# A change to a kernel

A Trainium2 kernel in Tile. Each change is traced through the code before it is run; then its result is given, and at the end why.

## The inputs

From the reference program:

~~~python
D_MODEL = 1024
BATCH = 1
SEQ = 512
DEPTH = 1
HEAD_DIM = 64
SSD_HEADS = 16
SSD_GROUPS = 2
SSD_STATE = 128
SSD_CONV = 4
SSD_CHUNK = 128
SSD_WIDTH = SSD_HEADS * HEAD_DIM
SSD_BC_WIDTH = SSD_GROUPS * SSD_STATE
SSD_XBC_WIDTH = SSD_WIDTH + 2 * SSD_BC_WIDTH
FOX_HEADS = 16
FOX_WIDTH = FOX_HEADS * HEAD_DIM
Q_BLOCK = 128
MIX_WIDTH = SSD_WIDTH + FOX_WIDTH
D_FF = 2816
FFN_CONV = 3
NORM_EPS = 1e-6
Z_END = SSD_WIDTH
XBC_END = Z_END + SSD_XBC_WIDTH
DT_END = XBC_END + SSD_HEADS
Q_END = DT_END + FOX_WIDTH
K_END = Q_END + FOX_WIDTH
V_END = K_END + FOX_WIDTH
IN_COLS = V_END + FOX_HEADS
kernel_name = 'hybrid_ssd_fox_convffn_layer'
_drawn_inputs = setup_inputs
def setup_inputs(seed: int = 0) -> dict:
    key = jax.random.key(seed)
    ks = jax.random.split(key, 20)
    L = DEPTH
    def nrm(k, shape, scale):
        return jax.random.normal(k, shape, jnp.float32) * scale
    def gain(k, n):
        return 1.0 + 0.02 * jax.random.normal(k, (L, n), jnp.float32)
    dt = jnp.exp(jax.random.uniform(ks[5], (L, SSD_HEADS), jnp.float32, math.log(1e-3), math.log(1e-1)))
    dt_bias = dt + jnp.log(-jnp.expm1(-dt))
    return {
        'x': nrm(ks[0], (BATCH, SEQ, D_MODEL), 1.0),
        'norm_mix_w': gain(ks[1], D_MODEL),
        'w_in': nrm(ks[2], (L, D_MODEL, IN_COLS), D_MODEL ** -0.5),
        'ssd_conv_w': nrm(ks[3], (L, SSD_CONV, SSD_XBC_WIDTH), SSD_CONV ** -0.5),
        'ssd_conv_b': nrm(ks[4], (L, SSD_XBC_WIDTH), 0.02),
        'ssd_dt_bias': dt_bias,
        'ssd_a_log': jnp.log(jax.random.uniform(ks[6], (L, SSD_HEADS), jnp.float32, 1.0, 16.0)),
        'ssd_d': 1.0 + 0.1 * jax.random.normal(ks[7], (L, SSD_HEADS), jnp.float32),
        'ssd_norm_w': gain(ks[8], SSD_WIDTH),
        'fox_f_bias': jax.random.uniform(ks[9], (L, FOX_HEADS), jnp.float32, 2.0, 5.0),
        'fox_q_norm_w': gain(ks[10], HEAD_DIM),
        'fox_k_norm_w': gain(ks[11], HEAD_DIM),
        'w_out': nrm(ks[12], (L, MIX_WIDTH, D_MODEL), MIX_WIDTH ** -0.5),
        'norm_ffn_w': gain(ks[13], D_MODEL),
        'w_up': nrm(ks[14], (L, D_MODEL, 2 * D_FF), D_MODEL ** -0.5),
        'ffn_conv_w': nrm(ks[15], (L, FFN_CONV, 2 * D_FF), FFN_CONV ** -0.5),
        'ffn_conv_b': nrm(ks[16], (L, 2 * D_FF), 0.02),
        'w_down': nrm(ks[17], (L, D_FF, D_MODEL), D_FF ** -0.5),
    }
def setup_inputs(seed=0):
    import zlib
    import numpy as np
    out = dict(_drawn_inputs(seed))
    spreads = {}
    factors = {'norm_mix_w': 2.676,
     'ssd_conv_b': 3.407,
     'ssd_norm_w': 4.867,
     'fox_q_norm_w': 8.0,
     'fox_k_norm_w': 8.0,
     'norm_ffn_w': 4.27,
     'ffn_conv_b': 4.466,
     'ssd_d': 22.612}
    for name, (base, spread) in spreads.items():
        noise = np.random.default_rng([zlib.crc32(name.encode()), seed]).standard_normal(out[name].shape)
        drawn = base * np.exp(spread * noise) if base else spread * noise
        out[name] = jnp.asarray(drawn.astype(out[name].dtype))
    for name, factor in factors.items():
        out[name] = (out[name] * factor).astype(out[name].dtype)
    return out
~~~

## The kernel

This version passes the check below.

~~~python
from contextlib import ExitStack
import concourse.bass as bass
import concourse.tile as tile
from concourse import mybir
from concourse._compat import with_exitstack
from concourse.masks import make_identity
F32 = mybir.dt.float32
F32R = mybir.dt.float32r
AF = mybir.ActivationFunctionType
ALU = mybir.AluOpType
AX = mybir.AxisListType
PSUM = bass.MemoryType.PSUM
P = 128
SEQ = 512
D = 1024
NK = D // P
NTB = SEQ // P
EPS = 1e-6
NEG = -1e30
SSD_HEADS = 16
GROUPS = 2
HPG = SSD_HEADS // GROUPS
FOX_GROUPS = 4
FOX_HPG = 4
HD = 64
D_FF = 2816
NFF = D_FF // P
C_MIX, C_FFN, C_SCW, C_SCB, C_FCW, C_FCB, C_QW, C_KW, C_END = 0, 8, 16, 64, 76, 208, 252, 253, 254
@with_exitstack
def tile_hybrid_layer(
    ctx: ExitStack,
    tc: tile.TileContext,
    x: bass.AP,
    xT: bass.AP,
    wdtf: bass.AP,
    wz: bass.AP,
    wxbc: bass.AP,
    wqkv: bass.AP,
    wout: bass.AP,
    wup: bass.AP,
    wdown: bass.AP,
    pcol: bass.AP,
    p48: bass.AP,
    ssd_norm_w: bass.AP,
    ssd_d: bass.AP,
    out: bass.AP,
):
    nc = tc.nc
    act, dve, pool, pe = nc.scalar, nc.vector, nc.gpsimd, nc.tensor
    cp = ctx.enter_context(tc.tile_pool(name="cp", bufs=1))
    wp = ctx.enter_context(tc.tile_pool(name="wp", bufs=2))
    pg = ctx.enter_context(tc.tile_pool(name="pg", bufs=4, space=PSUM))
    pm = ctx.enter_context(tc.tile_pool(name="pm", bufs=3, space=PSUM))
    po = ctx.enter_context(tc.tile_pool(name="po", bufs=1, space=PSUM))
    dp = ctx.enter_context(tc.tile_pool(name="dp", bufs=1, space=bass.MemoryType.DRAM))
    cs_d = dp.tile([32, SEQ], F32, tag="cs_d", name="cs_d")
    def raw(ap):
        return ap.bitcast(F32)
    def load_split(src, cols=1024, sub=None):
        r = wp.tile([P, cols], F32, tag="wraw", name="wraw", bufs=3)
        nc.sync.dma_start(r, src)
        h = wp.tile([P, cols], F32R, tag="wh", name="wh")
        l = wp.tile([P, cols], F32R, tag="wl", name="wl")
        act.copy(h, r)
        (sub or dve).tensor_tensor(out=l, in0=r, in1=raw(h), op=ALU.subtract)
        return h, l
    def mm3(o, ah, al, bh, bl, start, stop, grouped=True):
        kw = {} if grouped else {"skip_group_check": True}
        pe.matmul(o, ah, bh, start=start, stop=False, **kw)
        pe.matmul(o, ah, bl, start=False, stop=False, **kw)
        pe.matmul(o, al, bh, start=False, stop=stop, **kw)
    def bank(name="g"):
        return pg.tile([P, 512], F32, tag="g", name=name)
    def mbank(name="m"):
        return pm.tile([P, 512], F32, tag="m", name=name)
    def rsqrt(dst, src, scale, shape):
        dve.tensor_scalar(out=dst, in0=src, scalar1=scale, scalar2=EPS, op0=ALU.mult, op1=ALU.add)
        pool.tensor_tensor(out=dst, in0=dst, in1=mhalf[:, 0 : shape], op=ALU.pow)
    pc = cp.tile([P, C_END], F32, tag="pc", name="pc")
    nc.sync.dma_start(pc, pcol)
    ident = cp.tile([P, P], F32, tag="ident", name="ident")
    make_identity(nc, ident)
    ones = cp.tile([P, P], F32, tag="ones", name="ones")
    dve.memset(ones, 1.0)
    mhalf = cp.tile([P, 16], F32, tag="mhalf", name="mhalf")
    dve.memset(mhalf, -0.5)
    qw8 = cp.tile([P, 1], F32, tag="qw8", name="qw8")
    dve.tensor_scalar(out=qw8, in0=pc[:, C_QW : C_QW + 1], scalar1=HD**-0.5, scalar2=None, op0=ALU.mult)
    kw = pc[:, C_KW : C_KW + 1]
    half_w = cp.tile([P, C_FCW], F32, tag="half_w", name="half_w")
    dve.tensor_scalar(out=half_w, in0=pc[:, 0:C_FCW], scalar1=0.5, scalar2=None, op0=ALU.mult)
    x2 = cp.tile([P, NTB, D], F32, tag="x2", name="x2")
    def token_scale(rr, bc, junk_pool, junk_tag, junk_bufs):
        ss = cp.tile([P, NTB], F32, tag="ss", name="ss")
        for tb in range(NTB):
            junk = junk_pool.tile([P, D], F32, tag=junk_tag, name="junk", bufs=junk_bufs)
            act.activation(junk, x2[:, tb, :], AF.Square, accum_out=ss[:, tb : tb + 1])
        rsqrt(rr, ss, 1.0 / D, NTB)
        ps = mbank("rbc")
        for tb in range(NTB):
            dg = cp.tile([P, P], F32, tag="diag", name="diag", bufs=2)
            dve.tensor_scalar(out=dg, in0=ident, scalar1=rr[:, tb : tb + 1], scalar2=None, op0=ALU.mult)
            pe.matmul(ps[:, tb * P : (tb + 1) * P], ones, dg, start=True, stop=True)
        act.copy(bc, ps)
    actx = ExitStack()
    pa = actx.enter_context(tc.tile_pool(name="pa", bufs=1))
    xh = pa.tile([P, NK, SEQ], F32R, tag="xh", name="xh")
    xl = pa.tile([P, NK, SEQ], F32R, tag="xl", name="xl")
    R = pa.tile([P, SEQ], F32, tag="R", name="R")
    r = cp.tile([P, NTB], F32, tag="r", name="r")
    rhalf = cp.tile([P, NTB], F32, tag="rhalf", name="rhalf")
    dsk = pa.tile([P, SSD_HEADS], F32, tag="dsk", name="dsk")
    tokS = pa.tile([P, NTB, 2, 48], F32, tag="tokS", name="tokS")
    nacs = pa.tile([P, NTB, SSD_HEADS], F32, tag="nacs", name="nacs")
    eacs = pa.tile([P, NTB, SSD_HEADS], F32, tag="eacs", name="eacs")
    px_ctx = ExitStack()
    px = px_ctx.enter_context(tc.tile_pool(name="px", bufs=4))
    first = None
    for u in range(NK // 2):
        xr = px.tile([P, 2, SEQ], F32, tag="xr", name="xr")
        nc.sync.dma_start(xr.rearrange("p a b -> p (a b)"), xT[u])
        if first is None:
            first = load_split(wxbc[8])
        for j in range(2):
            k = 2 * u + j
            w = pc[:, C_MIX + k : C_MIX + k + 1]
            act.activation(xh[:, k, :], xr[:, j, :], AF.Copy, scale=w)
            dve.scalar_tensor_tensor(
                out=xl[:, k, :], in0=xr[:, j, :], scalar=w, in1=raw(xh[:, k, :]), op0=ALU.mult, op1=ALU.subtract
            )
    def feature_tile(src, m=P):
        h, l = src if isinstance(src, tuple) else load_split(src, NK * m, sub=pool)
        o = bank()
        for k in range(NK):
            mm3(
                o[:m, :], h[:, k * m : (k + 1) * m], l[:, k * m : (k + 1) * m], xh[:, k, :], xl[:, k, :],
                k == 0, k == NK - 1,
            )
        return o
    b0 = feature_tile(first)
    second = load_split(wxbc[10])
    nc.sync.dma_start(x2, x.rearrange("(t p) d -> p t d", p=P))
    token_scale(r, R, px, "xr", 4)
    dve.tensor_scalar(out=rhalf, in0=r, scalar1=0.5, scalar2=None, op0=ALU.mult)
    px_ctx.close()
    def out_proj(pairs, m, halves=(0, 1)):
        for half in halves:
            tiles = [bank("po") for _ in range(NTB)]
            for n, pair in enumerate(pairs):
                h, l = load_split(wout[pair, half], sub=pool)
                for j in range(2):
                    k = 2 * n + j
                    for tb in range(NTB):
                        s = slice(tb * P, (tb + 1) * P)
                        mm3(
                            tiles[tb], m[k][0][:, s], m[k][1][:, s], h[:, j * 512 : (j + 1) * 512],
                            l[:, j * 512 : (j + 1) * 512], k == 0, k == 2 * len(pairs) - 1,
                        )
            for tb in range(NTB):
                dst = x2[:, tb, half * 512 : (half + 1) * 512]
                dve.tensor_add(dst, tiles[tb], dst)
    pss_ctx = ExitStack()
    pss = pss_ctx.enter_context(tc.tile_pool(name="pss", bufs=1, reuse_waits="tile"))
    def tmp(tag, name):
        return pss.tile([P, 512], F32, tag=tag, name=name, bufs=4 if tag == "t" else 2)
    def dt_f():
        pdt = feature_tile(wdtf, 48)
        v48 = cp.tile([48, 2], F32, tag="v48", name="v48")
        nc.sync.dma_start(v48, p48)
        sgn = cp.tile([48, 1], F32, tag="sgn", name="sgn")
        dve.memset(sgn, -1.0)
        dve.memset(sgn[0:32], 1.0)
        sb = cp.tile([48, 1], F32, tag="sb", name="sb")
        dve.tensor_mul(sb, sgn, v48[:, 0:1])
        mv = cp.tile([48, 1], F32, tag="mv", name="mv")
        dve.memset(mv, -1.0)
        act.activation(mv[0:32], v48[0:32, 1:2], AF.Exp)
        dve.tensor_scalar(out=mv[0:32], in0=mv[0:32], scalar1=-1.0, scalar2=None, op0=ALU.mult)
        def pdtile(name):
            tags = {"u": "y", "e": "y", "den": "yt", "q": "yt", "ser": "xdt", "ad": "state", "cs": "xdt"}
            return tmp(tags[name], name)[:48, :]
        u = pdtile("u")
        e = pdtile("e")
        dve.tensor_mul(u, pdt[:48, :], R[:48, :])
        dve.tensor_scalar(out=u, in0=u, scalar1=sgn, scalar2=sb, op0=ALU.mult, op1=ALU.add)
        dve.scalar_tensor_tensor(out=e, in0=u, scalar=-1.0, in1=u, op0=ALU.mult, op1=ALU.min)
        act.activation(e, e, AF.Exp)
        den = pdtile("den")
        dve.tensor_scalar(out=den, in0=e, scalar1=2.0, scalar2=None, op0=ALU.add)
        dve.reciprocal(den, den)
        dve.tensor_mul(e, e, den)
        q = pdtile("q")
        dve.tensor_mul(q, e, e)
        ser = pdtile("ser")
        dve.tensor_scalar(out=ser, in0=q, scalar1=1.0 / 17, scalar2=None, op0=ALU.mult)
        for n in (15, 13, 11, 9, 7, 5, 3):
            dve.scalar_tensor_tensor(out=ser, in0=ser, scalar=1.0 / n, in1=q, op0=ALU.add, op1=ALU.mult)
        dve.scalar_tensor_tensor(out=ser, in0=ser, scalar=1.0, in1=e, op0=ALU.add, op1=ALU.mult)
        dve.tensor_scalar(out=u, in0=u, scalar1=0.0, scalar2=None, op0=ALU.max)
        dve.scalar_tensor_tensor(out=ser, in0=ser, scalar=2.0, in1=u, op0=ALU.mult, op1=ALU.add)
        ad = pdtile("ad")
        dve.tensor_scalar(out=ad, in0=ser, scalar1=mv, scalar2=None, op0=ALU.mult)
        cs = pdtile("cs")
        for c in range(NTB):
            s = slice(c * P, (c + 1) * P)
            for rows, init in ((slice(0, 32), 0.0), (slice(32, 48), cs[32:48, c * P - 1 : c * P] if c else 0.0)):
                dve.tensor_tensor_scan(
                    out=cs[rows, s], data0=ones[rows, :], data1=ad[rows, s], initial=init, op0=ALU.mult, op1=ALU.add
                )
        nc.sync.dma_start(cs_d[0:16, :], cs[0:16, :])
        nc.sync.dma_start(cs_d[16:32, :], cs[32:48, :])
        pt = mbank("pt48")
        for c in range(NTB):
            for j, t in enumerate((ser, cs)):
                o = (c * 2 + j) * 48
                pe.transpose(pt[:, o : o + 48], t[:, c * P : (c + 1) * P], ident[:48, :48])
        dve.tensor_copy(tokS.rearrange("p a b c -> p (a b c)"), pt[:, 0 : NTB * 96])
        dve.tensor_scalar(out=nacs, in0=tokS[:, :, 1, 0:16], scalar1=-1.0, scalar2=None, op0=ALU.mult)
        act.activation(eacs, tokS[:, :, 1, 0:16], AF.Exp)
        nc.sync.dma_start(dsk, ssd_d[0:1, :].to_broadcast([P, SSD_HEADS]))
    def ssd_proj(g):
        x_tok = [pss.tile([P, 512], F32, tag="x_tok", name="x_tok", bufs=7) for _ in range(NTB)]
        bT = pss.tile([P, SEQ], F32, tag="bT", name="bT", bufs=2)
        cT = pss.tile([P, SEQ], F32, tag="cT", name="cT", bufs=2)
        b_tok = pss.tile([P, NTB, P], F32, tag="b_tok", name="b_tok", bufs=2)
        gz = [pss.tile([P, 512], F32, tag="gz", name="gz", bufs=6) for _ in range(NTB)]
        for j in [8 + g, 10 + g] + list(range(4 * g, 4 * g + 4)):
            o = b0 if j == 8 else feature_tile(second if j == 10 else wxbc[j])
            xp = tmp("t", "xp")
            dve.tensor_mul(xp, o, R)
            dst = bT if j in (8, 9) else cT if j > 9 else tmp("t", "xs")
            cw = C_SCW + 4 * j
            act.activation(
                dst, xp, AF.Identity, scale=half_w[:, cw + 3 : cw + 4], bias=half_w[:, C_SCB + j : C_SCB + j + 1]
            )
            for s in range(1, 4):
                dve.scalar_tensor_tensor(
                    out=dst[:, s:], in0=xp[:, : SEQ - s], scalar=half_w[:, cw + 3 - s : cw + 4 - s], in1=dst[:, s:],
                    op0=ALU.mult, op1=ALU.add,
                )
            act.activation(xp, dst, AF.Tanh)
            dve.scalar_tensor_tensor(out=dst, in0=xp, scalar=1.0, in1=dst, op0=ALU.add, op1=ALU.mult)
            if j == 10:
                dt_f()
            if j < 10:
                t = mbank("xT")
                for c in range(NTB):
                    pe.transpose(t[:, c * P : (c + 1) * P], dst[:, c * P : (c + 1) * P], ident)
                tv = t.rearrange("p (c f) -> p c f", c=NTB)
                if j < 8:
                    jj = j - 4 * g
                    for c in range(NTB):
                        act.copy(x_tok[c][:, jj * P : (jj + 1) * P], tv[:, c, :])
                else:
                    act.copy(b_tok, tv)
        tiles = [bank("pz") for _ in range(NTB)]
        for kk in range(4):
            h, l = load_split(wz[g, kk], sub=pool)
            for j in range(2):
                k = 2 * kk + j
                for tb in range(NTB):
                    s = slice(tb * P, (tb + 1) * P)
                    mm3(
                        tiles[tb], xh[:, k, s], xl[:, k, s], h[:, j * 512 : (j + 1) * 512],
                        l[:, j * 512 : (j + 1) * 512], k == 0, k == NK - 1,
                    )
        for tb in range(NTB):
            th = tmp("t", "th")
            act.activation(gz[tb], tiles[tb], AF.Copy, scale=rhalf[:, tb : tb + 1])
            act.activation(th, tiles[tb], AF.Tanh, scale=rhalf[:, tb : tb + 1])
            dve.scalar_tensor_tensor(
                out=gz[tb], in0=th, scalar=1.0, in1=gz[tb], op0=ALU.add, op1=ALU.mult
            )
        return x_tok, bT, cT, b_tok, gz
    def heads(ap):
        return ap.rearrange("p (h d) -> p h d", h=HPG)
    def per_head(ap):
        return ap[:, :, None].broadcast_to([P, HPG, HD])
    def ssd_scan(g, x_tok, bT, cT, b_tok, gz):
        mh = pa.tile([P, 4, SEQ], F32R, tag="msh", name="msh")
        ml = pa.tile([P, 4, SEQ], F32R, tag="msl", name="msl")
        hs = slice(g * HPG, (g + 1) * HPG)
        nwb = pss.tile([P, 512], F32, tag="nwb", name="nwb")
        nc.sync.dma_start(nwb, ssd_norm_w[0:1, g * 512 : (g + 1) * 512].to_broadcast([P, 512]))
        state = None
        for c in range(NTB):
            s = slice(c * P, (c + 1) * P)
            sc = pss.tile([P, HPG, P], F32, tag="sc", name="sc", bufs=2)
            nc.sync.dma_start(sc, cs_d[None, hs, s].to_broadcast([P, HPG, P]))
            last = sc[:, :, P - 1]
            xdt = pss.tile([P, 512], F32, tag="xdt", name="xdt", bufs=2)
            pool.tensor_tensor(out=heads(xdt), in0=heads(x_tok[c]), in1=per_head(tokS[:, c, 0, hs]), op=ALU.mult)
            if c < NTB - 1:
                dte = pss.tile([P, 2, HPG], F32, tag="dte", name="dte", bufs=2)
                dve.tensor_sub(dte[:, 0, :], last, tokS[:, c, 1, hs])
                dve.tensor_copy(dte[:, 1, :], last)
                act.activation(dte, dte, AF.Exp)
            pool.affine_select(
                out=sc, in_=sc, pattern=[[0, HPG], [1, P]], compare_op=ALU.is_ge, fill=NEG, base=0,
                channel_multiplier=-1,
            )
            for h in range(HPG):
                act.activation(sc[:, h, :], sc[:, h, :], AF.Exp, bias=nacs[:, c, g * HPG + h : g * HPG + h + 1])
            cb = mbank("cb")
            pe.matmul(cb[:, :P], bT[:, s], cT[:, s], start=True, stop=True)
            dve.tensor_mul(sc, sc, cb[:, None, :P].broadcast_to([P, HPG, P]))
            yd = mbank("yd")
            for h in range(HPG):
                pe.matmul(yd[:, h * HD : (h + 1) * HD], sc[:, h, :], xdt[:, h * HD : (h + 1) * HD], start=True, stop=True)
            y = tmp("y", "y")
            pool.tensor_tensor(out=heads(y), in0=heads(x_tok[c]), in1=per_head(dsk[:, hs]), op=ALU.mult)
            dve.tensor_add(y, yd, y)
            if c > 0:
                yo = mbank("yo")
                pe.matmul(yo, cT[:, s], state, start=True, stop=True)
                t = tmp("yt", "yt")
                dve.tensor_mul(heads(t), heads(yo), per_head(eacs[:, c, hs]))
                dve.tensor_add(y, y, t)
            if c < NTB - 1:
                dve.tensor_mul(heads(xdt), heads(xdt), per_head(dte[:, 0, :]))
                st = mbank("st")
                pe.matmul(st, b_tok[:, c, :], xdt, start=True, stop=True)
                new = pss.tile([P, 512], F32, tag="state", name="state", bufs=2)
                if state is None:
                    dve.tensor_copy(new, st)
                else:
                    pool.tensor_tensor(out=heads(new), in0=heads(state), in1=per_head(dte[:, 1, :]), op=ALU.mult)
                    dve.tensor_add(new, st, new)
                state = new
            dve.tensor_mul(y, y, gz[c])
            ss = pss.tile([P, 1], F32, tag="ss", name="ss", bufs=2)
            t = tmp("yt", "yt")
            act.activation(t, y, AF.Square, accum_out=ss)
            rsqrt(ss, ss, 1.0 / 512, 1)
            dve.scalar_tensor_tensor(
                out=y, in0=y, scalar=ss, in1=nwb, op0=ALU.mult, op1=ALU.mult
            )
            tp = mbank("yT")
            for j in range(4):
                pe.transpose(tp[:, j * P : (j + 1) * P], y[:, j * P : (j + 1) * P], ident)
            tv = tp.rearrange("p (j f) -> p j f", j=4)
            act.copy(mh[:, :, s], tv)
            dve.tensor_sub(ml[:, :, s], tv, raw(mh[:, :, s]))
        return [(mh[:, j, :], ml[:, j, :]) for j in range(4)]
    pq_ctx = ExitStack()
    def qkv(gi):
        toks = []
        for t in range(3):
            tiles = [bank("pq") for _ in range(2)]
            for kh in range(2):
                h, l = load_split(wqkv[gi, t, kh], sub=pool)
                for j in range(4):
                    k = 4 * kh + j
                    for tb in range(NTB):
                        s = slice(tb * P, (tb + 1) * P)
                        o = tiles[tb // 2][:, (tb % 2) * 256 : (tb % 2 + 1) * 256]
                        mm3(
                            o, xh[:, k, s], xl[:, k, s], h[:, j * 256 : (j + 1) * 256], l[:, j * 256 : (j + 1) * 256],
                            k == 0 and tb % 2 == 0, k == NK - 1, grouped=False,
                        )
            if t < 2:
                tok = pa.tile([P, NTB, 256], F32, tag="tok", name="tok", bufs=4)
                ms = pa.tile([P, 16], F32, tag="ms", name="ms", bufs=2)
                for tb in range(NTB):
                    o = tiles[tb // 2][:, (tb % 2) * 256 : (tb % 2 + 1) * 256]
                    act.activation(tok[:, tb, :], o, AF.Copy, scale=r[:, tb : tb + 1])
                    sq = pa.tile([P, 256], F32, tag="sq", name="sq", bufs=2)
                    act.activation(sq, o, AF.Square, scale=r[:, tb : tb + 1])
                    dve.tensor_reduce(
                        out=ms[:, tb * 4 : tb * 4 + 4], in_=sq.rearrange("p (a b) -> p a b", b=HD), op=ALU.add, axis=AX.X
                    )
                rsqrt(ms, ms, 1.0 / HD, 16)
                tv = tok.rearrange("p t (h d) -> p (t h) d", d=HD)
                dve.tensor_mul(tv, tv, ms[:, :, None].broadcast_to([P, 16, HD]))
                toks.append(tok)
            else:
                v = pa.tile([P, NTB, FOX_HPG, 2 * HD], F32R, tag="v", name="v", bufs=2)
                for tb in range(NTB):
                    o = tiles[tb // 2][:, (tb % 2) * 256 : (tb % 2 + 1) * 256].rearrange("p (h d) -> p h d", d=HD)
                    act.activation(v[:, tb, :, 0:HD], o, AF.Copy, scale=r[:, tb : tb + 1])
                    dve.scalar_tensor_tensor(
                        out=v[:, tb, :, HD:], in0=o, scalar=r[:, tb : tb + 1], in1=raw(v[:, tb, :, 0:HD]),
                        op0=ALU.mult, op1=ALU.subtract,
                    )
        return toks[0], toks[1], v
    def fox(pf, gi, tq, tk, v):
        outs = []
        lo, hi = slice(0, HD), slice(HD, P)
        for pr in range(2):
            qs = [pf.tile([P, SEQ], F32R, tag="qs", name="qs", bufs=3) for _ in range(2)]
            ks = [pf.tile([P, 2, SEQ], F32R, tag="ks", name="ks", bufs=3) for _ in range(2)]
            for tok, w in ((tq, qw8), (tk, kw)):
                t = mbank("qkT")
                for tb in range(NTB):
                    pe.transpose(t[:, tb * P : (tb + 1) * P], tok[:, tb, pr * P : (pr + 1) * P], ident)
                for hd, (own, other) in enumerate(((lo, hi), (hi, lo))):
                    if tok is tq:
                        dsts = ((qs[hd][own, :], qs[hd][other, :]),)
                        h = qs[hd][own, :]
                        act.activation(h, t[own, :], AF.Copy, scale=w[own])
                        dve.scalar_tensor_tensor(
                            out=qs[hd][other, :], in0=t[own, :], scalar=w[own], in1=raw(h), op0=ALU.mult, op1=ALU.subtract
                        )
                    else:
                        h = ks[hd][own, 0, :]
                        act.activation(h, t[own, :], AF.Copy, scale=w[own])
                        dve.scalar_tensor_tensor(
                            out=ks[hd][own, 1, :], in0=t[own, :], scalar=w[own], in1=raw(h), op0=ALU.mult, op1=ALU.subtract
                        )
                        nc.sync.dma_start(raw(ks[hd][other, :, :]), raw(ks[hd][own, :, :]))
            osum = pf.tile([P, SEQ], F32, tag="osum", name="osum", bufs=2)
            for hd, (own, other) in enumerate(((lo, hi), (hi, lo))):
                lh = 2 * pr + hd
                head = gi * FOX_HPG + lh
                cum = pf.tile([P, SEQ], F32, tag="cum", name="cum", bufs=1)
                nc.sync.dma_start(cum, cs_d[16 + head : 17 + head, :].to_broadcast([P, SEQ]))
                nm = pf.tile([P, NTB], F32, tag="nm", name="nm", bufs=2)
                sm = pf.tile([P, NTB], F32, tag="sm", name="sm", bufs=2)
                nbh = pf.tile([P, 1280], F32, tag="nb", name="nb", bufs=2)
                lgh = pf.tile([P, 1280], F32, tag="lg", name="lg", bufs=2)
                base = [0, 128, 384, 768]
                nb = [nbh[:, b : b + (i + 1) * P] for i, b in enumerate(base)]
                lg = [lgh[:, b : b + (i + 1) * P] for i, b in enumerate(base)]
                for qb in range(NTB):
                    n = (qb + 1) * P
                    pool.tensor_scalar(
                        out=nb[qb], in0=cum[:, :n], scalar1=-1.0,
                        scalar2=tokS[:, qb, 1, 32 + head : 33 + head], op0=ALU.mult, op1=ALU.add,
                    )
                    pool.affine_select(
                        out=nb[qb][:, n - P :], in_=nb[qb][:, n - P :], pattern=[[-1, P]], compare_op=ALU.is_ge, fill=NEG,
                        base=0, channel_multiplier=1,
                    )
                for qb in range(NTB):
                    n = (qb + 1) * P
                    sps = mbank("S")
                    qst = qs[hd][:, qb * P : (qb + 1) * P]
                    pe.matmul(sps[:, :n], qst, ks[hd][:, 0, :n], start=True, stop=False)
                    pe.matmul(sps[:, :n], qst, ks[hd][:, 1, :n], start=False, stop=True)
                    dve.tensor_tensor_reduce(
                        out=lg[qb], in0=sps[:, :n], in1=nb[qb], scale=-1.0, scalar=-NEG, op0=ALU.add,
                        op1=ALU.min, accum_out=nm[:, qb : qb + 1],
                    )
                    act.activation(
                        lg[qb], lg[qb], AF.Exp, scale=-1.0, bias=nm[:, qb : qb + 1],
                        accum_out=sm[:, qb : qb + 1],
                    )
                dve.reciprocal(sm, sm)
                for qb in range(NTB):
                    n = (qb + 1) * P
                    dve.tensor_scalar(
                        out=lg[qb], in0=lg[qb], scalar1=sm[:, qb : qb + 1], scalar2=None, op0=ALU.mult
                    )
                ph = pf.tile([P, 1280], F32R, tag="ph", name="ph", bufs=2)
                pl = pf.tile([P, 1280], F32R, tag="pl", name="pl", bufs=2)
                off = 0
                where = {}
                for kbs in ((0,), (1, 3), (2,)):
                    t = mbank("pT")
                    w = 0
                    for kb in kbs:
                        where[kb] = off + w
                        for qb in range(kb, NTB):
                            pe.transpose(t[:, w : w + P], lg[qb][:, kb * P : (kb + 1) * P], ident)
                            w += P
                    act.copy(ph[:, off : off + w], t[:, :w])
                    dve.tensor_sub(pl[:, off : off + w], t[:, :w], raw(ph[:, off : off + w]))
                    off += w
                o = po.tile([P, 512], F32, tag="o", name="o")
                for kb in range(NTB):
                    w = SEQ - kb * P
                    s = slice(where[kb], where[kb] + w)
                    pe.matmul(
                        o[:, kb * P :], v[:, kb, lh, :], ph[:, s], start=kb == 0, stop=kb == NTB - 1, skip_group_check=True
                    )
                    pe.matmul(
                        o[:HD, kb * P :], v[:, kb, lh, 0:HD], pl[:, s], start=False, stop=kb == NTB - 1, skip_group_check=True
                    )
                act.copy(osum[own, :], o[other, :])
                dve.tensor_add(osum[own, :], o[own, :], osum[own, :])
            mh = pf.tile([P, SEQ], F32R, tag="mfh", name="mfh", bufs=2)
            ml = pf.tile([P, SEQ], F32R, tag="mfl", name="mfl", bufs=2)
            act.copy(mh, osum)
            dve.tensor_sub(ml, osum, raw(mh))
            outs.append((mh, ml))
        return outs
    st0 = ssd_proj(0)
    m0 = ssd_scan(0, *st0)
    st1 = ssd_proj(1)
    out_proj((0, 1), m0)
    m1 = ssd_scan(1, *st1)
    toks = [qkv(0)]
    pss_ctx.close()
    pf_ctx = ExitStack()
    pf = pf_ctx.enter_context(tc.tile_pool(name="pf", bufs=1, reuse_waits="tile"))
    mf = [fox(pf, 0, *toks[0])]
    toks.append(qkv(1))
    out_proj((2, 3), m1, (0,))
    mf.append(fox(pf, 1, *toks[1]))
    toks.append(qkv(2))
    out_proj((4,), mf[0])
    mf.append(fox(pf, 2, *toks[2]))
    toks.append(qkv(3))
    out_proj((5,), mf[1])
    mf.append(fox(pf, 3, *toks[3]))
    out_proj((2, 3), m1, (1,))
    out_proj((6,), mf[2])
    out_proj((7,), mf[3])
    pf_ctx.close()
    actx.close()
    pb = ctx.enter_context(tc.tile_pool(name="pb", bufs=1, reuse_waits="tile"))
    hh = pb.tile([P, NK, SEQ], F32R, tag="hh", name="hh")
    hl = pb.tile([P, NK, SEQ], F32R, tag="hl", name="hl")
    ah = pb.tile([P, NFF, SEQ], F32R, tag="ah", name="ah")
    al = pb.tile([P, NFF, SEQ], F32R, tag="al", name="al")
    R2 = pb.tile([P, SEQ], F32, tag="R2", name="R2")
    r2 = pb.tile([P, NTB], F32, tag="r2", name="r2")
    for tb in range(NTB):
        s = slice(tb * P, (tb + 1) * P)
        for half in range(2):
            t = mbank("hT")
            for j in range(4):
                k = half * 4 + j
                pe.transpose(t[:, j * P : (j + 1) * P], x2[:, tb, k * P : (k + 1) * P], ident)
            for j in range(4):
                k = half * 4 + j
                w = pc[:, C_FFN + k : C_FFN + k + 1]
                act.activation(hh[:, k, s], t[:, j * P : (j + 1) * P], AF.Copy, scale=w)
                dve.scalar_tensor_tensor(
                    out=hl[:, k, s], in0=t[:, j * P : (j + 1) * P], scalar=w, in1=raw(hh[:, k, s]),
                    op0=ALU.mult, op1=ALU.subtract,
                )
    token_scale(r2, R2, wp, "wraw", 3)
    for j in range(NFF):
        both = []
        for part in range(2):
            f = part * NFF + j
            h, l = load_split(wup[f])
            o = bank("up")
            for k in range(NK):
                ks = slice(k * P, (k + 1) * P)
                mm3(o, h[:, ks], l[:, ks], hh[:, k, :], hl[:, k, :], k == 0, k == NK - 1)
            xp = pb.tile([P, SEQ], F32, tag="up", name="up", bufs=3)
            dve.tensor_mul(xp, o, R2)
            a = pb.tile([P, SEQ], F32, tag="ua", name="ua", bufs=4)
            cw = C_FCW + 3 * f
            act.activation(a, xp, AF.Identity, scale=pc[:, cw + 2 : cw + 3], bias=pc[:, C_FCB + f : C_FCB + f + 1])
            for s in range(1, 3):
                dve.scalar_tensor_tensor(
                    out=a[:, s:], in0=xp[:, : SEQ - s], scalar=pc[:, cw + 2 - s : cw + 3 - s], in1=a[:, s:],
                    op0=ALU.mult, op1=ALU.add,
                )
            both.append(a)
        g, val = both
        act.activation(g, g, AF.Silu)
        pool.tensor_tensor(out=g, in0=g, in1=val, op=ALU.mult)
        act.copy(ah[:, j, :], g)
        dve.tensor_sub(al[:, j, :], g, raw(ah[:, j, :]))
    for half in range(2):
        if half == 0:
            tiles = [bank("pd") for _ in range(NTB)]
        else:
            tiles = [mbank("pd") for _ in range(3)] + [po.tile([P, 512], F32, tag="o", name="o")]
        for kp in range(NFF // 2):
            h, l = load_split(wdown[half, kp])
            for j in range(2):
                k = 2 * kp + j
                for tb in range(NTB):
                    s = slice(tb * P, (tb + 1) * P)
                    mm3(
                        tiles[tb], ah[:, k, s], al[:, k, s], h[:, j * 512 : (j + 1) * 512],
                        l[:, j * 512 : (j + 1) * 512], k == 0, k == NFF - 1,
                    )
        for tb in range(NTB):
            res = pb.tile([P, 512], F32, tag="up", name="res", bufs=3)
            dve.tensor_add(res, tiles[tb], x2[:, tb, half * 512 : (half + 1) * 512])
            nc.sync.dma_start(out[tb * P : (tb + 1) * P, half * 512 : (half + 1) * 512], res)
def _feature(w, np):
    k, n = w.shape
    return np.ascontiguousarray(w.reshape(k // 128, 128, n // 128, 128).transpose(2, 1, 0, 3)).reshape(n // 128, 128, k)
def _pairs(w, np):
    k, n = w.shape
    return np.ascontiguousarray(w.reshape(k // 256, 2, 128, n // 512, 512).transpose(0, 3, 2, 1, 4)).reshape(
        k // 256, n // 512, 128, 1024
    )
def _lay_out(i, np):
    w_in = i["w_in"][0]
    x = i["x"][0]
    def cols(v):
        return v.reshape(-1, 128).T
    def taps(v):
        t, n = v.shape
        return v.reshape(t, n // 128, 128).transpose(2, 1, 0).reshape(128, -1)
    dt, f = w_in[:, 2560:2576], w_in[:, 5648:5664]
    dtf = np.concatenate([dt, dt, f], axis=1)
    qw, kw = i["fox_q_norm_w"][0], i["fox_k_norm_w"][0]
    pcol = np.concatenate(
        [
            cols(i["norm_mix_w"][0]), cols(i["norm_ffn_w"][0]), taps(i["ssd_conv_w"][0]), cols(i["ssd_conv_b"][0]),
            taps(i["ffn_conv_w"][0]), cols(i["ffn_conv_b"][0]), np.concatenate([qw, qw])[:, None],
            np.concatenate([kw, kw])[:, None],
        ],
        axis=1,
    )
    db, fb, al = i["ssd_dt_bias"][0], i["fox_f_bias"][0], i["ssd_a_log"][0]
    p48 = np.stack([np.concatenate([db, db, fb]), np.concatenate([al, al, al])], axis=1)
    return {
        "x": x,
        "xT": x.T.reshape(4, 2, 128, 512).transpose(0, 2, 1, 3).reshape(4, 128, 1024),
        "wdtf": dtf.reshape(8, 128, 48).transpose(1, 0, 2).reshape(128, 384),
        "wz": _pairs(w_in[:, 0:1024], np).transpose(1, 0, 2, 3),
        "wxbc": _feature(w_in[:, 1024:2560], np),
        "wqkv": w_in[:, 2576:5648].reshape(2, 4, 128, 3, 4, 256).transpose(4, 3, 0, 2, 1, 5).reshape(4, 3, 2, 128, 1024),
        "wout": _pairs(i["w_out"][0], np),
        "wup": _feature(i["w_up"][0], np),
        "wdown": _pairs(i["w_down"][0], np).transpose(1, 0, 2, 3),
        "pcol": pcol,
        "p48": p48,
        "ssd_norm_w": i["ssd_norm_w"],
        "ssd_d": i["ssd_d"],
    }
def kernel(**inputs):
    import numpy as _np
    import concourse.bacc as _bacc
    from concourse.bass_utils import run_bass_kernel_spmd as _run
    nc = _bacc.Bacc("TRN2", target_bir_lowering=False, num_devices=1)
    arrays, args = {}, {}
    laid = _lay_out({k: _np.asarray(v) for k, v in inputs.items()}, _np)
    for name, a in laid.items():
        a = _np.ascontiguousarray(a)
        arrays[f"in_{name}_dram"] = a
        args[name] = nc.dram_tensor(f"in_{name}_dram", a.shape, mybir.dt.from_np(a.dtype), kind="ExternalInput").ap()
    o = nc.dram_tensor("out_0_dram", (SEQ, D), F32, kind="ExternalOutput").ap()
    with tile.TileContext(nc, schedule_with_timeline_sim=True) as tc:
        tile_hybrid_layer(tc, **args, out=o)
    res = _run(nc, [arrays], core_ids=[0])
    return res.results[0]["out_0_dram"].reshape(1, SEQ, D)
~~~

## The check

Each version is built for the chip and then run in the instruction-level simulator with its race detector on. The run must end, and the outputs must be finite and agree with the reference within bounds. A version can fail by a data race, a semaphore race, a deadlock, NaN or inf, wrong values, a read of memory that it has not written, or a refusal by the build. The simulator fills memory that was never written with NaN and refuses most reads of bytes that still belong to an earlier tile. Tile gives a tile its slot at its first write; tiles of one tag take their slots in the order in which the code first writes them, while other ready work may be reordered; a deadlock over slots is found when the kernel is built. The race detector takes semaphore waits and drains, with what follows from them, as order. Queue order serves between TensorE's matmuls and transposes, except in the row-tile case below; on another engine it does not order a compute instruction's write after an earlier compute instruction's read, whatever the distance. It also counts as data races, when nothing orders them, two engines on one PSUM bank and 32-partition quadrant, reads included; two matmuls from different row tiles of one tiling mode into one bank and quadrant; and two Pool instructions in which different Q7 cores both read or both write the same 16 partitions, the cores being counted from each operand's start partition. A wait on an engine's compute instruction covers its earlier compute instructions. Most reads of SBUF or PSUM bytes last written under another tensor's name are refused, padding included.

## Change 1, to the kernel above

~~~diff
--- before.py
+++ after.py
@@ -49,8 +49,8 @@
     act, dve, pool, pe = nc.scalar, nc.vector, nc.gpsimd, nc.tensor
     cp = ctx.enter_context(tc.tile_pool(name="cp", bufs=1))
     wp = ctx.enter_context(tc.tile_pool(name="wp", bufs=2))
-    pg = ctx.enter_context(tc.tile_pool(name="pg", bufs=4, space=PSUM))
-    pm = ctx.enter_context(tc.tile_pool(name="pm", bufs=3, space=PSUM))
+    pg = ctx.enter_context(tc.tile_pool(name="pg", bufs=3, space=PSUM))
+    pm = ctx.enter_context(tc.tile_pool(name="pm", bufs=4, space=PSUM))
     po = ctx.enter_context(tc.tile_pool(name="po", bufs=1, space=PSUM))
     dp = ctx.enter_context(tc.tile_pool(name="dp", bufs=1, space=bass.MemoryType.DRAM))
     cs_d = dp.tile([32, SEQ], F32, tag="cs_d", name="cs_d")
@@ -145,20 +145,17 @@
     px_ctx.close()
     def out_proj(pairs, m, halves=(0, 1)):
         for half in halves:
-            tiles = [bank("po") for _ in range(NTB)]
-            for n, pair in enumerate(pairs):
-                h, l = load_split(wout[pair, half], sub=pool)
-                for j in range(2):
-                    k = 2 * n + j
-                    for tb in range(NTB):
-                        s = slice(tb * P, (tb + 1) * P)
-                        mm3(
-                            tiles[tb], m[k][0][:, s], m[k][1][:, s], h[:, j * 512 : (j + 1) * 512],
-                            l[:, j * 512 : (j + 1) * 512], k == 0, k == 2 * len(pairs) - 1,
-                        )
+            ws = [load_split(wout[pair, half], sub=pool) for pair in pairs]
             for tb in range(NTB):
+                s = slice(tb * P, (tb + 1) * P)
+                o = bank("po")
+                for n, (h, l) in enumerate(ws):
+                    for j in range(2):
+                        k = 2 * n + j
+                        c = slice(j * 512, (j + 1) * 512)
+                        mm3(o, m[k][0][:, s], m[k][1][:, s], h[:, c], l[:, c], k == 0, k == 2 * len(pairs) - 1)
                 dst = x2[:, tb, half * 512 : (half + 1) * 512]
-                dve.tensor_add(dst, tiles[tb], dst)
+                dve.tensor_add(dst, o, dst)
     pss_ctx = ExitStack()
     pss = pss_ctx.enter_context(tc.tile_pool(name="pss", bufs=1, reuse_waits="tile"))
     def tmp(tag, name):
@@ -218,6 +215,22 @@
         dve.tensor_scalar(out=nacs, in0=tokS[:, :, 1, 0:16], scalar1=-1.0, scalar2=None, op0=ALU.mult)
         act.activation(eacs, tokS[:, :, 1, 0:16], AF.Exp)
         nc.sync.dma_start(dsk, ssd_d[0:1, :].to_broadcast([P, SSD_HEADS]))
+    def token_block(src):
+        tiles = [bank("pq") for _ in range(2)]
+        for kh in range(2):
+            h, l = load_split(src[kh], sub=pool)
+            for b in range(2):
+                for j in range(4):
+                    k = 4 * kh + j
+                    for c in range(2):
+                        tb = 2 * b + c
+                        s = slice(tb * P, (tb + 1) * P)
+                        mm3(
+                            tiles[b][:, c * 256 : (c + 1) * 256], xh[:, k, s], xl[:, k, s],
+                            h[:, j * 256 : (j + 1) * 256], l[:, j * 256 : (j + 1) * 256],
+                            k == 0 and c == 0, k == NK - 1, grouped=False,
+                        )
+        return tiles
     def ssd_proj(g):
         x_tok = [pss.tile([P, 512], F32, tag="x_tok", name="x_tok", bufs=7) for _ in range(NTB)]
         bT = pss.tile([P, SEQ], F32, tag="bT", name="bT", bufs=2)
@@ -253,24 +266,15 @@
                         act.copy(x_tok[c][:, jj * P : (jj + 1) * P], tv[:, c, :])
                 else:
                     act.copy(b_tok, tv)
-        tiles = [bank("pz") for _ in range(NTB)]
-        for kk in range(4):
-            h, l = load_split(wz[g, kk], sub=pool)
-            for j in range(2):
-                k = 2 * kk + j
-                for tb in range(NTB):
-                    s = slice(tb * P, (tb + 1) * P)
-                    mm3(
-                        tiles[tb], xh[:, k, s], xl[:, k, s], h[:, j * 512 : (j + 1) * 512],
-                        l[:, j * 512 : (j + 1) * 512], k == 0, k == NK - 1,
-                    )
-        for tb in range(NTB):
-            th = tmp("t", "th")
-            act.activation(gz[tb], tiles[tb], AF.Copy, scale=rhalf[:, tb : tb + 1])
-            act.activation(th, tiles[tb], AF.Tanh, scale=rhalf[:, tb : tb + 1])
-            dve.scalar_tensor_tensor(
-                out=gz[tb], in0=th, scalar=1.0, in1=gz[tb], op0=ALU.add, op1=ALU.mult
-            )
+        for half in range(2):
+            tiles = token_block(wz[2 * g + half])
+            for tb in range(NTB):
+                o = tiles[tb // 2][:, (tb % 2) * 256 : (tb % 2 + 1) * 256]
+                dst = gz[tb][:, half * 256 : (half + 1) * 256]
+                th = tmp("t", "th")[:, :256]
+                act.activation(dst, o, AF.Copy, scale=rhalf[:, tb : tb + 1])
+                act.activation(th, o, AF.Tanh, scale=rhalf[:, tb : tb + 1])
+                dve.scalar_tensor_tensor(out=dst, in0=th, scalar=1.0, in1=dst, op0=ALU.add, op1=ALU.mult)
         return x_tok, bT, cT, b_tok, gz
     def heads(ap):
         return ap.rearrange("p (h d) -> p h d", h=HPG)
@@ -346,18 +350,7 @@
     def qkv(gi):
         toks = []
         for t in range(3):
-            tiles = [bank("pq") for _ in range(2)]
-            for kh in range(2):
-                h, l = load_split(wqkv[gi, t, kh], sub=pool)
-                for j in range(4):
-                    k = 4 * kh + j
-                    for tb in range(NTB):
-                        s = slice(tb * P, (tb + 1) * P)
-                        o = tiles[tb // 2][:, (tb % 2) * 256 : (tb % 2 + 1) * 256]
-                        mm3(
-                            o, xh[:, k, s], xl[:, k, s], h[:, j * 256 : (j + 1) * 256], l[:, j * 256 : (j + 1) * 256],
-                            k == 0 and tb % 2 == 0, k == NK - 1, grouped=False,
-                        )
+            tiles = token_block(wqkv[gi, t])
             if t < 2:
                 tok = pa.tile([P, NTB, 256], F32, tag="tok", name="tok", bufs=4)
                 ms = pa.tile([P, 16], F32, tag="ms", name="ms", bufs=2)
@@ -387,8 +380,8 @@
         outs = []
         lo, hi = slice(0, HD), slice(HD, P)
         for pr in range(2):
-            qs = [pf.tile([P, SEQ], F32R, tag="qs", name="qs", bufs=3) for _ in range(2)]
-            ks = [pf.tile([P, 2, SEQ], F32R, tag="ks", name="ks", bufs=3) for _ in range(2)]
+            qs = [pf.tile([P, SEQ], F32R, tag="qs", name="qs", bufs=4) for _ in range(2)]
+            ks = [pf.tile([P, 2, SEQ], F32R, tag="ks", name="ks", bufs=4) for _ in range(2)]
             for tok, w in ((tq, qw8), (tk, kw)):
                 t = mbank("qkT")
                 for tb in range(NTB):
@@ -451,25 +444,24 @@
                     dve.tensor_scalar(
                         out=lg[qb], in0=lg[qb], scalar1=sm[:, qb : qb + 1], scalar2=None, op0=ALU.mult
                     )
-                ph = pf.tile([P, 1280], F32R, tag="ph", name="ph", bufs=2)
-                pl = pf.tile([P, 1280], F32R, tag="pl", name="pl", bufs=2)
-                off = 0
                 where = {}
-                for kbs in ((0,), (1, 3), (2,)):
+                for n, kbs in enumerate(((0,), (1, 3), (2,))):
+                    w = sum(SEQ - kb * P for kb in kbs)
                     t = mbank("pT")
+                    ph = pf.tile([P, w], F32R, tag="ph%d" % n, name="ph", bufs=2 if n == 0 else 1)
+                    pl = pf.tile([P, w], F32R, tag="pl%d" % n, name="pl", bufs=2 if n == 0 else 1)
                     w = 0
                     for kb in kbs:
-                        where[kb] = off + w
+                        where[kb] = (ph, pl, w)
                         for qb in range(kb, NTB):
                             pe.transpose(t[:, w : w + P], lg[qb][:, kb * P : (kb + 1) * P], ident)
                             w += P
-                    act.copy(ph[:, off : off + w], t[:, :w])
-                    dve.tensor_sub(pl[:, off : off + w], t[:, :w], raw(ph[:, off : off + w]))
-                    off += w
+                    act.copy(ph, t[:, :w])
+                    dve.tensor_sub(pl, t[:, :w], raw(ph))
                 o = po.tile([P, 512], F32, tag="o", name="o")
                 for kb in range(NTB):
-                    w = SEQ - kb * P
-                    s = slice(where[kb], where[kb] + w)
+                    ph, pl, w = where[kb]
+                    s = slice(w, w + SEQ - kb * P)
                     pe.matmul(
                         o[:, kb * P :], v[:, kb, lh, :], ph[:, s], start=kb == 0, stop=kb == NTB - 1, skip_group_check=True
                     )
@@ -558,9 +550,9 @@
         dve.tensor_sub(al[:, j, :], g, raw(ah[:, j, :]))
     for half in range(2):
         if half == 0:
-            tiles = [bank("pd") for _ in range(NTB)]
+            tiles = [mbank("pd") for _ in range(NTB)]
         else:
-            tiles = [mbank("pd") for _ in range(3)] + [po.tile([P, 512], F32, tag="o", name="o")]
+            tiles = [bank("pd") for _ in range(3)] + [po.tile([P, 512], F32, tag="o", name="o")]
         for kp in range(NFF // 2):
             h, l = load_split(wdown[half, kp])
             for j in range(2):
@@ -608,7 +600,7 @@
         "x": x,
         "xT": x.T.reshape(4, 2, 128, 512).transpose(0, 2, 1, 3).reshape(4, 128, 1024),
         "wdtf": dtf.reshape(8, 128, 48).transpose(1, 0, 2).reshape(128, 384),
-        "wz": _pairs(w_in[:, 0:1024], np).transpose(1, 0, 2, 3),
+        "wz": w_in[:, 0:1024].reshape(2, 4, 128, 4, 256).transpose(3, 0, 2, 1, 4).reshape(4, 2, 128, 1024),
         "wxbc": _feature(w_in[:, 1024:2560], np),
         "wqkv": w_in[:, 2576:5648].reshape(2, 4, 128, 3, 4, 256).transpose(4, 3, 0, 2, 1, 5).reshape(4, 3, 2, 128, 1024),
         "wout": _pairs(i["w_out"][0], np),
~~~

### Trace

1. The diff in order.
 - `pg` goes from 4 banks to 3, `pm` from 3 to 4; `po` stays at 1.
 - `out_proj`: all pair weights load first into `ws`, then one bank per `tb`.
 - New `token_block`: two banks, each with two 256-column halves; `kh`, then `b`, `j`, `c`.
 - The z projection in `ssd_proj` uses `token_block(wz[2*g+half])` and fills `gz` in 256-column halves; `th` is a 256-column view.
 - `qkv` calls `token_block(wqkv[gi, t])`.
 - `qs` and `ks` go from 3 slots to 4.
 - `ph`/`pl` split into tags `ph0..2`, `pl0..2`; `where` holds tuples.
 - `w_down` accumulators: half 0 in four `mbank`, half 1 in three `bank` plus `o`.
 - `wz` has a new host layout.

2. PSUM total: each `[P, 512]` F32 tile is 2 KiB, one bank. 3 + 4 + 1 = 8, the 8 banks per partition that the Trainium skill gives under PSUM. It fits exactly.

3. Live `g` banks at their highest. `b0` is one, consumed at `j == 8`. `feature_tile` needs one at a time, the FFN `bank("up")` one, `token_block` two, `out_proj` one, `w_down` half 1 three. Could a second `token_block` starve? With slots 0 and 1 held by half 0, half 1's `tiles[0]` takes slot 2; `tiles[1]` is first written at kh=0, b=1 and waits for slot 0, freed once ScalarE's tb=0 and tb=1 evacuations have read it. Those need only `gz` and a `t` slot, so they proceed.

4. `pm` banks: `w_down` half 0 needs four at once and has four. Earlier users (`hT`, `rbc`) are evacuated by instructions that do not need the new tiles. Half 1 takes three `g` banks left by `up` and the single `o` bank left by `fox`. No bank is asked for twice.

5. Weight slots in `out_proj`: `wh` and `wl` have 2 slots, `wraw` 3. With pairs `(0, 1)`, `ws` holds both `wh` slots until tb=3's last matmul. Does anything between need a third? The tb loop calls only `bank`, `mm3` and `tensor_add`, so no. Half 1 then waits for the release. For `(4,)` only one slot is held.

6. `out_proj` values: tb=0 with two pairs runs k=0,1,2,3; start at k=0, stop at `2 * len(pairs) - 1` = 3. Column slice `c` covers 0:512 and 512:1024, matching the `_pairs` layout's j. One bank is one group, and the add to `x2[:, tb, ...]` is issued after stop. The name `c` here is local. The sum order over k is unchanged.

7. The `fox` output tag `mfh` has 2 slots, yet `fox(pf, 1)` writes it before `out_proj((4,), mf[0])` in code order. Does the new bank split close a cycle? Releasing fox 0's two `mfh` tiles needs `out_proj((4,))`, which needs `g` banks after `qkv(2)`'s, and `wh` slots after the same. `qkv(2)` needs `tok` (4 slots, two freed by fox 0) and `v` (2 slots, one freed by fox 0). None uses `pm`, `po`, `ph` or `mfh`. So `out_proj((4,))` can run while fox 1 waits on `mfh`. The same holds for `(5,)` after `qkv(3)`, whose `tok` and `v` slots come from fox 1's reads, done before its `mfh` write. For fox 3, `out_proj((2, 3), m1, (1,))` and `out_proj((6,), mf[2])` use only `g` and weight slots, with `m1` complete. The chain is acyclic.

8. `token_block` accumulation. First trip: kh=0, b=0, j=0, c=0: start True clears the bank's bits and writes columns 0:256. c=1: start False, columns 256:512. The Trainium skill's PSUM page says `first_mm` clears the whole 2 KiB bank, so c=1's first matmul overwrites and later ones add. Then `bl` and `al` terms add. b=1 starts its own bank the same way. At kh=1, j=0, k=4: start False on both, adding. Last: k=7, stop on c=0 and c=1. PE order keeps c=0 before c=1, and k ascending within each bank. tb = 2b+c agrees with the reader's `tiles[tb // 2]` and `(tb % 2) * 256`.

9. The new `wz` layout: `reshape(2, 4, 128, 4, 256)` is (kh, j, p, block, n); transpose (3,0,2,1,4) gives (block, kh, p, j, n), flattened to (4, 2, 128, 1024). Row is (4kh+j)*128+p, matching k = 4*kh+j; columns 256*block with block = 2g+half, i.e. g*512+half*256. This fills `gz[tb][:, half*256:...]`. Middle check: g=1, half=0 is block 2, columns 512:768. Correct. `src[kh]` yields [128, 1024], matching `wraw`.

10. `gz` and `th`: `Copy` writes `dst`, `Tanh` writes the 256-column `th`, then VectorE computes in place on SBUF. Both PSUM reads are ScalarE, so no second engine reads those banks; PE writes to them are ordered by Tile's same-bank tracking. Both halves of `gz` are written before `dve.tensor_mul(y, y, gz[c])`; no unwritten column of `th` is read. The `t` tag has 4 slots and each `th` dies at its VectorE op. The `gz` first writes still follow code order, after scan 0 for g=1.

11. `ph`/`pl` indices: n=0: kbs (0,), w=512, `where[0]`=(ph0, pl0, 0). n=1: kbs (1, 3), w=384+128=512, `where[1]` offset 0, `where[3]` offset 384. n=2: w=256, `where[2]` offset 0. The inner loop rebuilds w to the tile width before `act.copy(ph, t[:, :w])`. Readers: kb=0 0:512, kb=1 0:384, kb=2 0:256, kb=3 384:512. All are written and full. The `n` and `w` shadowing reaches no later stale use: `ph, pl, w = where[kb]` rebinds.

12. `ph1` and `ph2` have one slot. Head h+1's `act.copy` into `ph1` waits for head h's kb=3 matmul. That needs head h's ph0..ph2 (each different tags, all obtainable) and `o`, freed by head h-1's two `osum` ops. Head h+1's `pT` may hold `mbank` slots meanwhile, but head h's three `pT` tiles come first in the tag order. No cycle.

13. SBUF in `pf`: old ph+pl = 2*2*5120 = 20480 bytes. New = 2*(2*2048 + 2048 + 1024) = 14336, saving 6144. `qs` adds 2048 and `ks` 4096, adding 6144. Net zero; the other pools are unchanged.

14. `qs`/`ks` with 4 slots: each tile is still written on both halves (`own`, and `other` by VectorE or DMA) before the matmuls, and more slots only loosen waits. Engines and dtypes are as legal: F32R destinations in SBUF from PSUM sources, one PSUM input per VectorE op.

15. Weighing: no fault follows from the steps. The riskiest access is the c=1 column group in `token_block` begun without start; it closes with `k == 0 and c == 0` clearing the whole bank just before it on the same queue. The remaining doubt is slot scheduling around `mfh` and the one-slot `ph1`, closed by steps 7 and 12. The forecast is a pass.

Verdict before the run: it passes the check (chance of passing: 90 in 100).

### Result

The version passed the check.

## Why change 1 passed

A near version was refused by the build:

~~~text
ValueError: Not enough space for pool "pss" with 74.1875 kb per partition, max_allocated=0 in MemoryType.SB. There was 74.03125 kb per partition left
  Pool allocated at kernel.py:160
  line 627, in kernel: tile_hybrid_layer(tc, **args, out=o)
~~~

From that version to this one:

~~~diff
--- before.py
+++ after.py
@@ -272,5 +272,5 @@
                 o = tiles[tb // 2][:, (tb % 2) * 256 : (tb % 2 + 1) * 256]
                 dst = gz[tb][:, half * 256 : (half + 1) * 256]
-                th = pss.tile([P, 256], F32, tag="th", name="th", bufs=2)
+                th = tmp("t", "th")[:, :256]
                 act.activation(dst, o, AF.Copy, scale=rhalf[:, tb : tb + 1])
                 act.activation(th, o, AF.Tanh, scale=rhalf[:, tb : tb + 1])
~~~

The tight place is SBUF space in `pss`. The new z projection needs a 256-column scratch for Tanh, and the line `th = tmp("t", "th")[:, :256]` takes it from tag `t`, whose four `[P, 512]` slots were already counted.

The code gives the sum per partition. The 2 KiB slots are `x_tok` 14, `bT` 4, `cT` 4, `b_tok` 4, `gz` 12, `t` 8, `nwb` 2, `xdt` 4, `state` 4, `y` 4 and `yt` 4 KiB, and `sc` takes 8 KiB. That is 72 KiB. The two small tags come to 192 bytes: `dte` 2 × 64 and `ss` 2 × 32, if each `ss` slot is padded to 32 bytes. The total is 72.1875 KiB, as before the change.

The near version differs only in `pss.tile([P, 256], F32, tag="th", name="th", bufs=2)`. That adds 2 × 1024 bytes, giving the 74.1875 kb of its message against 74.03125 kb left, 160 bytes too many. This version leaves 1.84375 KiB.

The rule comes from the message and the pool's tags: without `offset=`, each tag reserves `bufs` slots of its own, even for scratch that dies at once. Sharing `t` is safe because each `th` is last read by the `scalar_tensor_tensor` that follows it.

On a chip. No chip run of this version is shown, and a pass in the simulator leaves that open.

The trace in hindsight. The forecast was right. Steps 10 and 13 came nearest the deciding fact: `th` lives in the `t` tag, and other SBUF pools are "unchanged". No step added up `pss` or saw that its margin is 1.84375 KiB.

Step 5: "holds both `wh` slots until tb=3's last matmul". The first pair's slot is last read at tb=3, k=1; only the second pair's lasts to k=3.

Step 7: "fox 1's reads, done before its `mfh` write". The `pr` = 1 reads of `tq`, `tk` and `v` follow the `pr` = 0 `mfh` write in code order. The chain is still acyclic, since `out_proj((4,), mf[0])` frees the `mfh` slots that fox 1 waits for.

The pass settles, at the build, the slot doubts of steps 7 and 12 and, for the simulator, the half-bank accumulation of step 8.

To carry over. When a rewritten stage needs a new scratch tile in a nearly full pool, sum the pool's tags by `bufs` and slot bytes, and see whether the scratch reuses an existing tag or adds one.
